# A change to a kernel

A Trainium2 kernel in Tile. Each change is traced through the code before it is run; then its result is given, and at the end why.

## The inputs

From the reference program:

~~~python
D_MODEL = 1024
BATCH = 1
SEQ = 1024
DEPTH = 2
CHUNK = 64
Q_BLOCK = 128
N_EVEN = (DEPTH + 1) // 2
N_ODD = DEPTH // 2
MLA_HEADS = 8
MLA_Q_LORA = 384
MLA_KV_LORA = 256
MLA_NOPE = 64
MLA_ROPE = 32
MLA_V = 64
SB_HEADS = 8
SB_HEAD_DIM = 64
SB_W = SB_HEADS * SB_HEAD_DIM
AB_WIDTH = MLA_HEADS * MLA_V + SB_W
AB_IN = MLA_Q_LORA + MLA_KV_LORA + MLA_ROPE + 3 * SB_W + AB_WIDTH
DIFF_HEADS = 8
DIFF_HEAD_DIM = 64
DIFF_QK = DIFF_HEADS * 2 * DIFF_HEAD_DIM
DIFF_WIDTH = DIFF_HEADS * 2 * DIFF_HEAD_DIM
DIFF_IN = 2 * DIFF_QK + 2 * DIFF_WIDTH
REL_BUCKETS = 32
REL_MAX_DIST = 128
ROPE_THETA = 10000.0
NORM_EPS = 1e-6
SUBLN_EPS = 1e-5
NEG_INF = -1e30
kernel_name = 'hybrid_mla_stickbreak_diffattn_encoder'
_drawn_inputs = setup_inputs
def setup_inputs(seed: int = 0) -> dict:
    key = jax.random.key(seed)
    ks = jax.random.split(key, 24)
    nrm = lambda k, shape, s: jax.random.normal(k, shape, jnp.float32) * s
    D = D_MODEL
    return {
        'x': nrm(ks[0], (BATCH, SEQ, D), 1.0),
        'c': nrm(ks[1], (BATCH, D), 1.0),
        'pos_offset': (jax.random.randint(ks[2], (BATCH,), 0, 64) * CHUNK).astype(jnp.int32),
        'rel_bias_table': nrm(ks[3], (REL_BUCKETS, DIFF_HEADS), 0.5),
        'ada_w': nrm(ks[4], (DEPTH, D, 3 * D), D ** -0.5),
        'ada_b': nrm(ks[5], (DEPTH, 3 * D), 0.01),
        'norm_g': 1.0 + nrm(ks[6], (DEPTH, D), 0.01),
        'final_g': 1.0 + nrm(ks[7], (D,), 0.01),
        'ab_w_in': nrm(ks[8], (N_EVEN, D, AB_IN), D ** -0.5),
        'ab_q_norm_g': 1.0 + nrm(ks[9], (N_EVEN, MLA_Q_LORA), 0.01),
        'ab_kv_norm_g': 1.0 + nrm(ks[10], (N_EVEN, MLA_KV_LORA), 0.01),
        'ab_w_uq': nrm(ks[11], (N_EVEN, MLA_Q_LORA, MLA_HEADS * (MLA_NOPE + MLA_ROPE)), MLA_Q_LORA ** -0.5),
        'ab_w_ukv': nrm(ks[12], (N_EVEN, MLA_KV_LORA, MLA_HEADS * (MLA_NOPE + MLA_V)), MLA_KV_LORA ** -0.5),
        'ab_w_out': nrm(ks[13], (N_EVEN, AB_WIDTH, D), AB_WIDTH ** -0.5),
        'dif_w_in': nrm(ks[14], (N_ODD, D, DIFF_IN), D ** -0.5),
        'dif_lam_q1': nrm(ks[15], (N_ODD, DIFF_HEAD_DIM), 0.1),
        'dif_lam_k1': nrm(ks[16], (N_ODD, DIFF_HEAD_DIM), 0.1),
        'dif_lam_q2': nrm(ks[17], (N_ODD, DIFF_HEAD_DIM), 0.1),
        'dif_lam_k2': nrm(ks[18], (N_ODD, DIFF_HEAD_DIM), 0.1),
        'dif_subln_g': 1.0 + nrm(ks[19], (N_ODD, 2 * DIFF_HEAD_DIM), 0.01),
        'dif_w_out': nrm(ks[20], (N_ODD, DIFF_WIDTH, D), DIFF_WIDTH ** -0.5),
    }
def setup_inputs(seed=0):
    import zlib
    import numpy as np
    out = dict(_drawn_inputs(seed))
    spreads = {}
    factors = {'ada_b': 4.59,
     'norm_g': 8.0,
     'final_g': 34.347,
     'ab_q_norm_g': 8.0,
     'ab_kv_norm_g': 8.0,
     'dif_lam_q1': 4.693,
     'dif_lam_k1': 6.304,
     'dif_lam_q2': 4.985,
     'dif_lam_k2': 8.0,
     'dif_subln_g': 64.0,
     'rel_bias_table': 3.043}
    for name, (base, spread) in spreads.items():
        noise = np.random.default_rng([zlib.crc32(name.encode()), seed]).standard_normal(out[name].shape)
        drawn = base * np.exp(spread * noise) if base else spread * noise
        out[name] = __import__('jax').numpy.asarray(drawn.astype(out[name].dtype))
    for name, factor in factors.items():
        out[name] = (out[name] * factor).astype(out[name].dtype)
    return out
~~~

## The kernel

This version passes the check below. Parts that the changes do not touch are left out, as marked.

~~~python
import math
from contextlib import ExitStack
import numpy as np
import concourse.bass as bass
import concourse.tile as tile
from concourse import mybir
from concourse.masks import make_identity
from concourse._compat import with_exitstack
F32 = mybir.dt.float32
F32R = mybir.dt.float32r
BF16 = mybir.dt.bfloat16
I32 = mybir.dt.int32
AF = mybir.ActivationFunctionType
ALU = mybir.AluOpType
AX = mybir.AxisListType
PSUM = bass.MemoryType.PSUM
DRAM = bass.MemoryType.DRAM
P = 128
D = 1024
S = 1024
KC = D // P
NT = S // P
NB_AB = 22
NEG = -1e30
ORDER = (4, 0, 5, 1, 6, 2, 7, 3)
LAM_INIT = 0.8 - 0.6 * math.exp(-0.3)
NREL = 1152
NZB = 4
VB0 = 2
EH = "pool"
EL = "pool"
N_FILL = (3, 3, 3, 3, 2, 2, 4, 4)
QB1 = 3
N_AHEAD = ((0, "vs", 1), (1, "zt", 2), (4, "w_st", 2), (5, "w_st", 2))
SC = "avavavvv"
LOK = lambda k, g: k in (0, 7)
WLO = ("vec", "pool")
PT1 = 3
ZB1 = 2
INV_FREQ = (
# ... lines 41 to 45 left out
BUCKET_STARTS = (
# ... lines 47 to 51 left out
def _two_pi_parts():
    rest = 2.0 * math.pi
    parts = []
    for _ in range(3):
        m, e = math.frexp(rest)
        part = math.ldexp(math.floor(m * 1024.0) / 1024.0, e)
        parts.append(part)
        rest -= part
    parts.append(rest)
    return parts
@with_exitstack
def kernel_body(ctx, tc, a, out):
    nc = tc.nc
    mm = nc.tensor.matmul
    def dma(dst, src):
        dst = dst.bitcast(F32) if dst.dtype == F32R else dst
        src = src.bitcast(F32) if src.dtype == F32R else src
        return nc.sync.dma_start(dst, src)
    const = ctx.enter_context(tc.tile_pool(name="const", bufs=1))
    wpool = ctx.enter_context(tc.tile_pool(name="wpool", bufs=2))
    rpool = ctx.enter_context(tc.tile_pool(name="rpool", bufs=16))
    dram = ctx.enter_context(tc.tile_pool(name="dram", bufs=1, space=DRAM))
    ps_s = ctx.enter_context(tc.tile_pool(name="ps_s", bufs=3, space=PSUM))
    ps_t = ctx.enter_context(tc.tile_pool(name="ps_t", bufs=2, space=PSUM))
    ps_v = ctx.enter_context(tc.tile_pool(name="ps_v", bufs=1, space=PSUM))
    ps_d = ctx.enter_context(tc.tile_pool(name="ps_d", bufs=2, space=PSUM))
    def res(name, dt=F32R):
        return rpool.tile([P, S], dt, name=name, tag="res")
    def s_bank():
        return ps_s.tile([P, 512], F32, name="sc", tag="sc")
    def t_bank():
        return ps_t.tile([P, 512], F32, name="tr", tag="tr")
    def v_bank():
        return ps_v.tile([P, 512], F32, name="pv", tag="pv")
    def d_bank():
        return ps_d.tile([P, 512], F32, name="psd", tag="psd")
    zs_d = dram.tile([4, P, S], F32, name="zs_d")
    yh_d = [dram.tile([8, P, S], F32, name=f"yh{i}_d") for i in range(2)]
    yl_d = [dram.tile([8, P, S], F32, name=f"yl{i}_d") for i in range(2)]
    cqh_d = dram.tile([3, P, S], F32, name="cqh_d")
    cql_d = dram.tile([3, P, S], F32, name="cql_d")
    ckh_d = dram.tile([2, P, S], F32, name="ckh_d")
    ckl_d = dram.tile([2, P, S], F32, name="ckl_d")
    tq_d = dram.tile([2, P, S], F32, name="tq_d")
    rq_d = dram.tile([NT, P], F32, name="rq_d")
    rkv_d = dram.tile([NT, P], F32, name="rkv_d")
    krot_d = dram.tile([P, S], F32, name="krot_d")
    xp_d = dram.tile([S, D], F32, name="xp_d")
    x1_d = dram.tile([S, D], F32, name="x1_d")
    rel_r = dram.tile([8, NREL], F32, name="rel_r")
    rel_d = dram.tile([8, 24, NREL], F32, name="rel_d")
    rin_d = dram.tile([8, NT, P], F32, name="rin_d")
    rst_d = dram.tile([8, NT, P], F32, name="rst_d")
    gate_d = dram.tile([2, D], F32, name="gate_d")
    smalls = const.tile([P, 82], F32, name="smalls")
# ... lines 107 to 109 left out
    identf = const.tile([P, P], F32, name="identf")
    make_identity(nc, identf)
    identb = const.tile([P, P], BF16, name="identb")
    make_identity(nc, identb)
    ones_sq = const.tile([P, P], F32, name="ones_sq")
    nc.gpsimd.memset(ones_sq, 1.0)
    ones = ones_sq[:, 0:1]
    mask_sb = const.tile([P, P], BF16, name="mask_sb")
# ... lines 118 to 120 left out
    mask_ch = const.tile([P, P], BF16, name="mask_ch")
    nc.gpsimd.memset(mask_ch, 0.0)
    nc.gpsimd.memset(mask_ch[0:64, 64:128], NEG)
    modc = [const.tile([P, 16], F32, name=f"modc{i}") for i in range(2)]
    gsc = [const.tile([P, 8], F32, name=f"gsc{i}") for i in range(2)]
    c_act = const.tile([P, 8], F32, name="c_act")
    neglam = const.tile([P, 1], F32, name="neglam")
    subgl = const.tile([P, 1], F32, name="subgl")
    def sub(eng, out_, x_, y_):
        return (nc.vector if eng == "vec" else nc.gpsimd).tensor_tensor(out_, x_, y_, op=ALU.subtract)
    def split(hi, lo, src, eng_hi="act", eng_lo="vec"):
        if eng_hi == "act":
            nc.scalar.copy(hi, src)
        else:
            (nc.vector if eng_hi == "vec" else nc.gpsimd).tensor_copy(hi, src)
        return sub(eng_lo, lo, src, hi.bitcast(F32))
    def wprep(src, n=1024, eng_hi="act", eng_lo="pool", alloc=None):
        st = wpool.tile([P, 1024], F32, name="w_st", tag="w_st")
        dma(st[:, :n], src)
        alloc = alloc or (lambda name: wpool.tile([P, 1024], F32R, name=name, tag=name))
        hi, lo = alloc("w_hi"), alloc("w_lo")
        split(hi[:, :n], lo[:, :n], st[:, :n], eng_hi, eng_lo)
        return hi[:, :n], lo[:, :n]
    def mm3(ps, sh, sl, mh, ml, start, stop):
        mm(ps, sh, mh, start=start, stop=False)
        mm(ps, sh, ml, start=False, stop=False)
        mm(ps, sl, mh, start=False, stop=stop)
    def dense_fm(w, rhs, evac, bank=None):
        wh, wl = (t.rearrange("p (k c) -> p k c", c=P) for t in w)
        nk = len(rhs)
        for half in range(2):
            ps = (bank or d_bank)()
            sl = slice(half * 512, half * 512 + 512)
            for k in range(nk):
                mm3(ps, wh[:, k, :], wl[:, k, :], rhs[k][0][:, sl], rhs[k][1][:, sl], k == 0, k == nk - 1)
            evac(ps, half, sl)
    def rstd_cols(pool, ss, n, scale, eps, name, extra=None):
        h, r, t = (pool.tile([P, n], F32, name=name + x, tag=name + x, bufs=2) for x in "hrt")
        if extra is None:
            nc.vector.tensor_scalar(h, ss, scale, eps, op0=ALU.mult, op1=ALU.add)
        else:
            nc.vector.scalar_tensor_tensor(t, extra, eps, extra, op0=ALU.mult, op1=ALU.mult)
            nc.vector.scalar_tensor_tensor(h, ss, scale, t, op0=ALU.mult, op1=ALU.add)
        ri = r.bitcast(I32)
        nc.vector.tensor_scalar(ri, h.bitcast(I32), 1, None, op0=ALU.logical_shift_right)
        nc.vector.tensor_scalar(ri, ri, -1, 0x5F3759DF, op0=ALU.mult, op1=ALU.add)
        nc.vector.tensor_scalar(h, h, -0.5, None, op0=ALU.mult)
        for _ in range(3):
            nc.vector.tensor_mul(t, r, r)
            nc.vector.tensor_mul(t, t, h)
            nc.vector.scalar_tensor_tensor(r, t, 1.5, r, op0=ALU.add, op1=ALU.mult)
        return r
    def row_out(pool, cols, n, dst, bank):
        tr = bank()
        nc.tensor.transpose(tr[0:n, 0:P], cols, identf)
        row = pool.tile([16, P], F32, name="row", tag="row", bufs=2)
        nc.vector.tensor_copy(row[0:n], tr[0:n, 0:P])
        dma(dst, row[0:n])
    def row_bc(src, n):
        o = src.rearrange("(o t) p -> o (t p)", o=1)
        if src.shape[0] == NT:
            return o.to_broadcast([n, S])
        return o.rearrange("o (b x) -> o b x", b=2).to_broadcast([n, 2, 256])
    def cols_bc(dg, cols, bank):
        ps = bank()
        for n in range(4):
            sl = slice(n * P, n * P + P)
            nc.vector.tensor_scalar(dg[:, sl], identf, cols[:, n:n + 1], None, op0=ALU.mult)
            mm(ps[:, sl], ones_sq, dg[:, sl], start=True, stop=True)
        return ps
    def row_sums(tile_of, nt, bank):
        ps = bank()
        for t in range(nt):
            mm(ps[:, t:t + 1], tile_of(t), ones, start=True, stop=True)
        return ps[:, 0:nt]
    def modulate(pool, hT, layer, k, sl, src, eng_hi, eng_lo):
        hf = pool.tile([P, 512], F32, name="hf", tag="hf", bufs=3)
        nc.scalar.activation(hf, src, AF.Identity, scale=gsc[layer][:, k:k + 1], bias=modc[layer][:, k:k + 1])
        return split(hT[k][0][:, sl], hT[k][1][:, sl], hf, eng_hi, eng_lo)
    def mod_finish(layer):
        nc.vector.tensor_scalar(gsc[layer], modc[layer][:, 8:16], 1.0, None, op0=ALU.add)
        nc.vector.tensor_mul(gsc[layer], gsc[layer], ng[:, layer * 8:layer * 8 + 8])
    def z_evac(z, func, scale):
        def evac(ps, half, sl):
            nc.scalar.activation(z[:, sl], ps, func, scale=scale)
            if func == AF.Sigmoid:
                nc.vector.tensor_mul(z[:, sl], z[:, sl], ps)
            else:
                nc.vector.scalar_tensor_tensor(z[:, sl], z[:, sl], 1.0, ps, op0=ALU.add, op1=ALU.mult)
        return evac
    def v_evac(vs, scale=None):
        def evac(ps, half, sl):
            if scale is None:
                nc.scalar.copy(vs[:, sl], ps)
            else:
                nc.vector.tensor_mul(vs[:, sl], ps, scale[:, sl])
        return evac
    def v_rows(vs, hi, lo, n):
        for g in range(2):
            tr = t_bank()
            for j in range(4):
                nc.tensor.transpose(tr[:, j * P:(j + 1) * P], vs[:, (4 * g + j) * P:(4 * g + j + 1) * P], identf)
            src = tr.rearrange("p (t e d) -> p t e d", t=4, e=n)
            nc.scalar.copy(hi(g), src)
            sub("vec", lo(g), src, hi(g).bitcast(F32))
    def v_pair(vs, vt):
        v_rows(vs, lambda g: vt[:, 4 * g:4 * g + 4, 0::3, :], lambda g: vt[:, 4 * g:4 * g + 4, 1:3, :], 2)
    def pieces(i):
        L = P * (i + 1)
        if i < 4:
            return [(0, L, max(256, L))]
        return [(0, 512, 512), (512, L - 512, max(256, L - 512))]
    def scores(i, pairs, mask):
        q = slice(i * P, i * P + P)
        got = []
        for lo_, n, nn in pieces(i):
            ps = s_bank()
            diag = mask is not None and lo_ <= i * P < lo_ + n
            for m, (st, mv) in enumerate(pairs):
                mm(ps[:, :nn], st[:, q], mv[:, lo_:lo_ + nn], start=m == 0, stop=not diag and m == len(pairs) - 1)
            if diag:
                mm(ps[:, i * P - lo_:i * P - lo_ + P], identb, mask, start=False, stop=True)
            got.append((ps[:, :n], slice(lo_, lo_ + n)))
        return got
    def transpose_chunk(c, pa, pb):
        tiles = []
        for j in range(c + 1):
            tr = t_bank()
            lo_ = 0 if j < c else P
            if j < c:
                nc.tensor.transpose(tr[:, 0:P], pa[:, (2 * j + 1) * P:(2 * j + 2) * P], identf)
            nc.tensor.transpose(tr[:, P:256], pb[:, (2 * j + 1) * P:(2 * j + 2) * P], identf)
            nc.tensor.transpose(tr[:, 256:384], pa[:, 2 * j * P:(2 * j + 1) * P], identf)
            nc.tensor.transpose(tr[:, 384:512], pb[:, 2 * j * P:(2 * j + 1) * P], identf)
            th = pools["pt"].tile([P, 512], F32R, name="pt_h", tag="pt_h")
            tl = pools["pt"].tile([P, 512], F32R, name="pt_l", tag="pt_l")
            if j == c:
                nc.gpsimd.memset(th[:, 0:P].bitcast(F32), 0.0)
                nc.gpsimd.memset(tl[:, 0:P].bitcast(F32), 0.0)
            split(th[:, lo_:], tl[:, lo_:], tr[:, lo_:], "act", "vec")
            tiles.append((th, tl))
        return tiles
    def pv_chunk(dst, tiles, passes):
        n = len(tiles)
        for j, tt in enumerate(tiles):
            for m in range(2):
                kb = 2 * j + 1 - m
                ps_ = passes(kb)
                for x, (st, w) in enumerate(ps_):
                    mm(dst, st, tt[w][:, m * 256:m * 256 + 256],
                       start=j == 0 and m == 0 and x == 0,
                       stop=j == n - 1 and m == 1 and x == len(ps_) - 1)
    def run_heads(weights_fn, passes, done, mid=None):
        pt = {}
        pv = None
        for idx, i in enumerate(ORDER):
            pt[i] = weights_fn(i)
            if mid is not None and idx in (3, 7):
                mid(idx // 4)
            if idx in (2, 3, 6, 7):
                c = i // 2
                b = 0 if c < 2 else 1
                if idx in (2, 6):
                    pv = v_bank()
                tiles = transpose_chunk(c, pt[2 * c], pt[2 * c + 1])
                pv_chunk(pv[:, b * 256:b * 256 + 256], tiles, passes)
                if idx in (3, 7):
                    done(pv, 0 if idx == 3 else 1)
    def w_tile(i):
        if i < 4:
            return pools["pw"].tile([P, 512], F32, name="f0", tag="f0", bufs=2)
        return pools["pw"].tile([P, 1024], F32, name="g0", tag="g0", bufs=3)
    def u_tile(i):
        if i < 4:
            return pools["pu"].tile([P, 514], F32, name="f1", tag="f1", bufs=2)
        return pools["pu"].tile([P, 1026], F32, name="g1", tag="g1", bufs=2)
    def qk_dense(w, hT, b_t, bank=None):
        a_t = pools["qk"].tile([P, S], F32R, name="qk_a", tag="qk_a")
        k_t = pools["qk"].tile([P, S], F32R, name="qk_k", tag="qk_k")
        def evac(ps, half, sl):
            split(a_t[:, sl], k_t[:, sl], ps, "act", "vec")
        dense_fm(w, hT, evac, bank)
        dma(b_t[0:64], k_t[0:64])
        dma(k_t[0:64], a_t[64:128])
        dma(a_t[64:128], a_t[0:64])
        return a_t, b_t, k_t
    def zero_lo(n, pool):
        ts = [pool.tile([P, S], F32R, name=f"qk_b{j}", tag=f"qk_b{j}", bufs=1) for j in range(n)]
        for t_ in ts:
            nc.gpsimd.memset(t_[64:128].bitcast(F32), 0.0)
        return ts
    def half_passes(vt, e):
        st = lambda kb: vt[:, kb, 2 * e:2 * e + 2, :].rearrange("p s d -> p (s d)")
        return lambda kb: [(st(kb), 0), (st(kb), 1)]
    def par_view(ap, par):
        return ap.rearrange("p (b c x) -> p c b x", b=2, c=2)[:, par]
    def halves(ap):
        return ap.rearrange("p (b x) -> p b x", b=2)
    def col(i):
        return (i // 2) % 2 * 4 + i // 4 * 2 + i % 2
    def put_y(layer, blk, par, y, keep, pool, tag_h, tag_l, bufs):
        if keep is not None:
            split(halves(keep[par][0]), halves(keep[par][1]), y, "act", "vec")
            return
        yh = pool.tile([P, 512], F32R, name="yh", tag=tag_h, bufs=bufs)
        yl = pool.tile([P, 512], F32R, name="yl", tag=tag_l, bufs=bufs)
        split(halves(yh), halves(yl), y, "act", "pool")
        dma(par_view(yh_d[layer][blk], par), halves(yh))
        dma(par_view(yl_d[layer][blk], par), halves(yl))
    def keep_y():
        return [(pools["qk"].tile([P, S], F32R, name="y_h", tag="qk_a")[:, :512],
                 pools["qk"].tile([P, S], F32R, name="y_l", tag="qk_k")[:, :512]) for _ in range(2)]
    def finish_half(pool, pv, par, e, ot):
        mine = slice(0, 64) if e == 0 else slice(64, 128)
        other = slice(64, 128) if e == 0 else slice(0, 64)
        cp = pool.tile([P, 512], F32, name="cp", tag="cp", bufs=1)
        nc.scalar.copy(cp[mine], pv[other])
        nc.vector.tensor_tensor(par_view(ot, par)[mine], halves(pv)[mine], halves(cp)[mine], op=ALU.add)
    def load_wo(layer, half, f2s, alloc, gate, eng):
        wo = {}
        for f2 in f2s:
            st = wpool.tile([P, 1024], F32, name="w_st", tag="w_st")
            dma(st, a[f"wo{layer}"][half, f2])
            st2 = st.rearrange("p (x c) -> p x c", x=2)
            for x in range(2):
                eng.tensor_tensor(st2[:, x], st2[:, x], gate, op=ALU.mult)
            hi = alloc(f"wo{layer}{half}h{f2}")
            lo = alloc(f"wo{layer}{half}l{f2}")
            split(hi, lo, st, "act", "pool")
            for x in range(2):
                wo[2 * f2 + x] = (hi[:, x * 512:x * 512 + 512], lo[:, x * 512:x * 512 + 512])
        return wo
    def load_y(layer, t, f0, n, pool=None):
        yt = []
        for src, nm in ((yh_d[layer], "hi"), (yl_d[layer], "lo")):
            if pool is None:
                y_ = wpool.tile([P, 1024], F32R, name="w_" + nm, tag="w_" + nm)
            else:
                y_ = pool.tile([P, 4 * P], F32R, name="y_" + nm, tag="y_" + nm, bufs=2)
            y_ = y_.rearrange("p (f c) -> p f c", c=P)[:, :n, :]
            dma(y_, src[f0:f0 + n, :, t * P:t * P + P].rearrange("f p c -> p f c"))
            yt.append(y_)
        return {f0 + j: (yt[0][:, j, :], yt[1][:, j, :]) for j in range(n)}
    def rows_of(y2, t, f):
        o = col(t) % 4 * P
        return {f: tuple(y_[:, o:o + P] for y_ in y2[col(t) // 4])}
    def cycle_bank():
        cyc[0] += 1
        return (s_bank, s_bank, s_bank, d_bank, d_bank)[cyc[0] % 5]()
    def out_half(ys, wo, fs, x_, xr, bank):
        ps = bank()
        for n, f in enumerate(fs):
            mm3(ps, ys[f][0], ys[f][1], wo[f][0], wo[f][1], n == 0, n == len(fs) - 1)
        nc.vector.tensor_tensor(x_, ps, xr, op=ALU.add)
    def load_gate(pool, layer, half):
        g = pool.tile([P, 512], F32, name="gate", tag="gate", bufs=1)
        dma(g, gate_d[layer:layer + 1, half * 512:half * 512 + 512].to_broadcast([P, 512]))
        return g
    def ada_sweep(pool, src, acc):
        for kk in range(KC):
            st = pool.tile([P, 2048], F32, name="ada_st", tag="ld", bufs=NLD)
            src(st, slice(kk * P, (kk + 1) * P))
            for q in range(4):
                s_, a_ = (t[:, q * 512:q * 512 + 512] for t in (st, acc))
                if kk == 0:
                    nc.vector.tensor_scalar(a_, s_, c_act[:, 0:1], None, op0=ALU.mult)
                else:
                    nc.vector.scalar_tensor_tensor(a_, s_, c_act[:, kk:kk + 1], a_, op0=ALU.mult, op1=ALU.add)
            yield kk
    def ada_cols(dst, bias, acc):
        ps = t_bank()
        for n in range(16):
            mm(ps[:, n:n + 1], acc[:, n * P:n * P + P], ones, start=True, stop=True)
        nc.vector.tensor_tensor(dst.rearrange("p (i n) -> p i n", n=8), ps[:, 0:16].rearrange("p (i n) -> p i n", n=8), bias, op=ALU.add)
    pools = {}
    cyc = [0]
    NLD = 6
    X_TAGS = [("lsq0", 1), ("lsq1", 1), ("lsq2", 1), ("zb", 2), ("zb", 2), ("lat_h", 2), ("lat_h", 2), ("lat_l", 2)]
    hT = [(res(f"h0h{k}"), res(f"h0l{k}")) for k in range(KC)]
    with tc.tile_pool(name="a0", bufs=1, reuse_waits="tile") as a0:
        sgc = a0.tile([P, 8], F32, name="sgc")
# ... lines 402 to 404 left out
        def ada_load(k):
            ada_st[k] = a0.tile([P, KC, 256], F32, name="ada_st", tag="ld", bufs=NLD)
            dma(ada_st[k].rearrange("p r c -> p (r c)"), a["ada_k"][k])
            return ada_st[k]
        xts = []
        junka = a0.tile([P, 2, D], F32, name="junka", tag="acc")
        for g in range(2):
            ss = a0.tile([P, 4], F32, name="ss", tag="ss", bufs=2)
            for j in range(4):
                t = 4 * g + j
                tag, bufs = X_TAGS[t]
                xt = a0.tile([P, D], F32, name="xt", tag=tag, bufs=bufs)
                dma(xt, a["x"][t * P:t * P + P, :])
                if j % 2:
                    junk = a0.tile([P, D], F32, name="junk", tag="junk")
# ... lines 420 to 433 left out
        def ada_block(k):
            st = ada_st[k] if k in ada_st else ada_load(k)
            ac = a0.tile([P, 256], F32, name="ack", tag="ack", bufs=2)
# ... lines 437 to 453 left out
        w3 = a0.tile([P, 2, 1024], F32R, name="w3", tag="acc")
# ... lines 455 to 464 left out
        w4 = a0.tile([P, 2, 1024], F32R, name="w4", tag="ld", bufs=NLD)
        wk = [wprep(a["w0"][19], alloc=lambda name: w4[:, 0 if name == "w_hi" else 1, :])]
        tab = a0.tile([32, 8], F32, name="tab")
        dma(tab, a["tab"])
        rows = a0.tile([8, NREL], F32, name="rows", tag="junk")
        for s3 in range(3):
            cl = slice(s3 * 384, s3 * 384 + 384)
            oh = a0.tile([32, 512], F32, name="oh", tag="hf", bufs=3)
# ... lines 473 to 477 left out
        def ada_rest():
            def src(st, r):
                dma(st[:, 0:1024], a["ada_w"][0, r, 2048:3072])
                dma(st[:, 1024:2048], a["ada_w"][1, r, 2048:3072])
            bias = adab.rearrange("p (i n) -> p i n", n=8)
            for n in range(2):
                acc = a0.tile([P, 2048], F32, name="acc", tag="acc")
                yield from ada_sweep(a0, src if n == 0 else lambda st, r: dma(st, a["ada_w"][1, r, 0:2048]), acc)
                if n == 0:
                    gt = a0.tile([P, 16], F32, name="gt")
# ... lines 488 to 492 left out
        def more(n):
            with tc.issue_after(ready.ins), tc.issue_after(behind.ins):
                for _ in range(n):
                    next(rest, None)
        def latent(nblk, w_first, gain, hi_d, lo_d, row_d, banks=None):
            tags = [("lsq0", 1), ("lsq1", 1), ("lsq2", 1)] if banks else [("zb", 2)] * 2
            sq = [a0.tile([P, S], F32, name="lsq", tag=tag, bufs=bufs) for tag, bufs in tags]
            for b in range(nblk):
                lh = a0.tile([P, S], F32R, name="lat_h", tag="lat_h", bufs=2)
                ll = a0.tile([P, S], F32R, name="lat_l", tag="lat_l", bufs=2)
                def evac(ps, half, sl):
                    nc.scalar.activation(sq[b][:, sl], ps, AF.Square)
                    nc.scalar.activation(lh[:, sl], ps, AF.Copy, scale=gain[:, b:b + 1])
                    nc.vector.scalar_tensor_tensor(ll[:, sl], ps, gain[:, b:b + 1], lh[:, sl].bitcast(F32),
                                                   op0=ALU.mult, op1=ALU.subtract)
# ... lines 508 to 520 left out
        krt = a0.tile([P, S], F32, name="krt", tag="lat_h", bufs=2)
        def kr_evac(ps, half, sl):
            nc.vector.tensor_mul(krt[:, sl], ps, cs[:, sl])
        behind = latent(3, 16, qg, cqh_d, cql_d, rq_d, first)
        with tc.issue_after(ready.ins):
            pos_i = a0.tile([P, 1], I32, name="pos_i")
            dma(pos_i, a["pos"].to_broadcast([P, 1]))
            pos_f = a0.tile([P, 1], F32, name="pos_f")
            nc.vector.tensor_copy(pos_f, pos_i)
            ar = a0.tile([P, S], F32, name="ar", tag="ld", bufs=NLD)
            dma(ar, a["arange"].to_broadcast([P, S]))
            cs = a0.tile([P, S], F32, name="cs", tag="cs")
            nred = a0.tile([P, S], F32, name="nred", tag="junk")
# ... lines 534 to 542 left out
            lamt = a0.tile([P, 4, 64], F32, name="lamt", tag="ld", bufs=NLD)
            dma(lamt.rearrange("p n d -> p (n d)"), a["lam"].to_broadcast([P, 256]))
            lj = a0.tile([P, 2, 64], F32, name="lj")
            nc.vector.tensor_mul(lj, lamt[:, 0::2, :], lamt[:, 1::2, :])
            le = a0.tile([P, 2], F32, name="le")
# ... lines 548 to 552 left out
        rqb = a0.tile([P, S], F32, name="rqb", tag="lsq2", bufs=1)
# ... lines 554 to 556 left out
        te = a0.tile([P, S], F32, name="te", tag="lsq0")
# ... lines 558 to 560 left out
        to = a0.tile([P, S], F32, name="to", tag="lsq1")
# ... lines 562 to 566 left out
        krc = a0.tile([P, S], F32, name="krc", tag="lat_l", bufs=2)
# ... lines 568 to 575 left out
        for b in range(NZB):
            z = a0.tile([P, S], F32, name="zb", tag="zb", bufs=2)
# ... lines 578 to 583 left out
    enter = lambda st, name, bufs, side="left": st.enter_context(
        tc.tile_pool(name=name, bufs=bufs, side=side, reuse_waits="tile"))
# ... lines 586 to 590 left out
    yp = enter(atb, "yp0", 2)
    mp = enter(atb, "mp", 1)
# ... lines 593 to 595 left out
    def v_tiles():
        vs = yp.tile([P, S], F32, name="vs", tag="vs", bufs=1)
        vt = yp.tile([P, NT, 4, 64], F32R, name="vt", tag="vt", bufs=VB0)
        return vs, vt
    qb = zero_lo(2, zp)
    for pr in range(4):
        ot = yp.tile([P, S], F32, name="ot", tag="ot", bufs=1)
        vs, vt = v_tiles()
# ... lines 604 to 606 left out
        zt = zp.tile([P, S], F32, name="zt", tag="zt")
        for e in range(2):
            a_t, b_t, k_t = qk[e]
            def sb_weights(i):
                L = P * (i + 1)
                u, w = u_tile(i), w_tile(i)
                nc.gpsimd.memset(u[:, L:L + 1], 1.0)
                for ps, sl in scores(i, [(a_t, k_t), (b_t, k_t)], mask_sb):
                    nc.scalar.activation(u[:, sl], ps, AF.Sigmoid, scale=-0.125)
                    nc.scalar.activation(w[:, sl], ps, AF.Sigmoid, scale=0.125)
                ur = u[:, 0:L][:, ::-1]
                nc.vector.tensor_tensor_scan(ur, ur, ur, 1.0, op0=ALU.mult, op1=ALU.bypass)
                nc.vector.tensor_mul(w[:, :L], w[:, :L], u[:, 1:L + 1])
                return w
            run_heads(sb_weights, half_passes(vt, e), lambda pv, par: finish_half(yp, pv, par, e, ot))
            if e == 0:
                qk.append(qk_dense(wprep(a["w0"][2 * pr + 1]), hT, qb[1]))
                dense_fm(wprep(a["w0"][8 + pr]), hT, z_evac(zt, AF.Sigmoid, 1.0))
        if pr < 4 - NZB:
            zm = zp.tile([P, S], F32, name="zt", tag="zt")
            dense_fm(wprep(a["w0"][12 + NZB + pr]), hT, z_evac(zm, AF.Sigmoid, 1.0))
            dma(zs_d[NZB + pr], zm)
        nc.gpsimd.tensor_mul(ot, ot, zt)
        for par in range(2):
            put_y(0, 4 + pr, par, par_view(ot, par), None, yp, "yh", "yl", 1)
    sbp.close()
    mla = ExitStack()
# ... lines 634 to 641 left out
    rkv = mp.tile([P, S], F32, name="rkv")
    dma(rkv, row_bc(rkv_d, P))
    for b in range(3):
        cq.append((res(f"cqh{b}"), res(f"cql{b}")))
# ... lines 646 to 650 left out
    kst = [(res(f"ksh{e}"), res(f"ksl{e}")) for e in range(2)]
    rr = (slice(64, 128), slice(0, 64))
    nr = (slice(0, 64), slice(64, 128))
    for half in range(2):
        sl = slice(half * 512, half * 512 + 512)
        kr_t = mp.tile([P, 512], F32, name="kr_t", tag="mq_f", bufs=2)
        dma(kr_t, krot_d[:, sl])
        for e in range(2):
            split(kst[e][0][rr[e], sl], kst[e][1][rr[e], sl], kr_t[rr[e]], "act", "pool")
    wo_alloc = lambda n: wop.tile([P, S], F32R, name=n, tag="wo")
    def rows_part(half, wo, fs, src):
        sl = slice(half * 512, half * 512 + 512)
        for t in range(NT):
            ys = load_y(0, t, fs[0], len(fs), mf)
            xr = mf.tile([P, 512], F32, name="xr", tag="xr", bufs=1)
            dma(xr, src[t * P:t * P + P, sl])
            out_half(ys, wo, fs, xr, xr, d_bank)
            dma(xp_d[t * P:t * P + P, sl], xr)
            yield
    def fill():
        for half in range(2):
            yield from rows_part(half, load_wo(0, half, (2, 3), wo_alloc, load_gate(mf, 0, half), nc.gpsimd), (4, 5, 6, 7), a["x"])
        yield from rows_part(0, wo_a, (0, 1, 2), xp_d)
    filler = fill()
    y_last = None
    def mla_prep(h):
        pr, e = divmod(h, 2)
        qh_ = qkp.tile([P, S], F32R, name="mq_h", tag="qk_a")
        ql_ = qkp.tile([P, S], F32R, name="mq_l", tag="qk_k")
        def q_evac(ps, half, sl):
            qt = mp.tile([P, 512], F32, name="mq_f", tag="mq_f", bufs=2)
            nc.vector.tensor_mul(qt, ps, tq[e][:, sl])
            split(qh_[:, sl], ql_[:, sl], qt, "act", "pool")
        def kn_evac(ps, half, sl):
            knp = mp.tile([P, 512], F32, name="kn_f", tag="mq_f", bufs=2)
            nc.vector.tensor_mul(knp, ps, rkv[:, sl])
            for e_ in range(2):
                split(kst[e_][0][nr[e_], sl], kst[e_][1][nr[e_], sl], knp[nr[e_]], "act", "pool")
        if e == 0:
            pair["wq"] = wprep(a["wuq"][pr], 768, EH, EL)
        dense_fm([w[:, e * 384:e * 384 + 384] for w in pair["wq"]], cq, q_evac)
        if e == 0:
            pair["ot"] = yp.tile([P, S], F32, name="ot", tag="ot", bufs=1)
            vs, pair["vt"] = v_tiles()
            wkv = wprep(a["wukv"][pr], 512, EH, EL)
            dense_fm([w[:, 0:256] for w in wkv], ck, v_evac(vs, rkv))
            dense_fm([w[:, 256:512] for w in wkv], ck, kn_evac)
            v_pair(vs, pair["vt"])
            pair["zt"] = mf.tile([P, S], F32, name="zt", tag="zt", bufs=1)
            dma(pair["zt"], zs_d[pr])
        return qh_, ql_
    pair = {}
    prep = mla_prep(0)
    for h in range(8):
        pr, e = divmod(h, 2)
        qh_, ql_ = prep
        vt, ot, zt = pair["vt"], pair["ot"], pair["zt"]
        if h == 6:
            wo_a = load_wo(0, 0, (0, 1), res, load_gate(mf, 0, 0), nc.gpsimd)
        if h == 7:
            y_last = keep_y()
        kh_, kl_ = kst[e]
        lst = mp.tile([P, NT], F32, name="lst", tag="lst", bufs=2)
        lst2 = mp.tile([P, 4], F32, name="lst2", tag="lst2", bufs=2)
        def mla_weights(i):
            w = w_tile(i)
            st = mp.tile([P, 3], F32, name="st", tag="st", bufs=4)
            got = scores(i, [(qh_, kh_), (qh_, kl_), (ql_, kh_)], mask_ch)
            for n, (ps, sl) in enumerate(got):
                nc.vector.reduce_max(st[:, n:n + 1], ps, axis=AX.X)
            if i < 4:
                nc.vector.tensor_scalar(st[:, 2:3], st[:, 0:1], -mscale, None, op0=ALU.mult)
            else:
                nc.vector.tensor_scalar(st[:, 2:3], st[:, 0:1], st[:, 1:2], -mscale, op0=ALU.max, op1=ALU.mult)
            c1, c2 = col(i), col(i) // 4 * 2 + i % 2
            for n, (ps, sl) in enumerate(got):
                nc.scalar.activation(w[:, sl], ps, AF.Exp, scale=mscale, bias=st[:, 2:3],
                                     accum_out=lst[:, c1:c1 + 1] if n == 0 else lst2[:, c2:c2 + 1])
            return w
        def mla_mid(par):
            c1 = slice(4 * par, 4 * par + 4)
            rl = mp.tile([P, 4], F32, name="rl", tag="rl", bufs=2)
            nc.vector.tensor_tensor(lst[:, 4 * par + 2:4 * par + 4], lst[:, 4 * par + 2:4 * par + 4],
                                    lst2[:, 2 * par:2 * par + 2], op=ALU.add)
            nc.vector.reciprocal(rl, lst[:, c1])
            row_out(mp, rl, 4, rin_d[h, c1], t_bank)
            rb = mp.tile([P, 512], F32, name="rb", tag="rb", bufs=1)
            dma(halves(rb)[nr[e]], row_bc(rin_d[h, c1], 64))
            z_ = par_view(zt, par)
            nc.gpsimd.tensor_tensor(z_[nr[e]], halves(rb)[nr[e]], z_[nr[e]], op=ALU.mult)
        def mla_done(pv, par):
            finish_half(yp, pv, par, e, ot)
            if e == 1:
                z_, o_ = par_view(zt, par), par_view(ot, par)
                nc.vector.tensor_tensor(o_, o_, z_, op=ALU.mult)
                put_y(0, pr, par, o_, y_last, yp, "yh", "yl", 1)
        run_heads(mla_weights, half_passes(vt, e), mla_done, mla_mid)
        if h < 7:
            prep = mla_prep(h + 1)
        for _ in range(N_FILL[h]):
            next(filler)
    next(filler, None)
    wo_b = load_wo(0, 1, (0, 1), wo_alloc, load_gate(mf, 0, 1), nc.gpsimd)
    hT = [(res(f"h1h{k}"), res(f"h1l{k}")) for k in range(KC)]
    mla.close()
    atb.close()
    with tc.tile_pool(name="c0", bufs=1, reuse_waits="tile") as c0:
        xr_of = lambda: c0.tile([P, D], F32, name="xr", tag="xr", bufs=2)
        junk = c0.tile([P, D], F32, name="junk")
        xr2 = [xr_of() for _ in range(2)]
        xs = {t: c0.tile([P, D], F32, name=f"x1_{t}") for t in (0, 1, 4, 5, 2, 3, 6, 7)}
        ssq = [c0.tile([P, 4], F32, name=f"ss{g}") for g in range(2)]
        for t in (0, 1, 4, 5, 2, 3, 6, 7):
            ys = load_y(0, t, 0, 3)
            ys.update(rows_of(y_last, t, 3))
            if t < 2:
                xr = wpool.tile([P, 1024], F32, name="w_st", tag="w_st")
            elif t in (4, 5):
                xr = xr2[t - 4]
            else:
                xr = xr_of()
            dma(xr, xp_d[t * P:t * P + P, :])
            for wo, fs, sl in ((wo_b, (0, 1, 2, 3), slice(512, 1024)), (wo_a, (3,), slice(0, 512))):
                out_half(ys, wo, fs, xs[t][:, sl], xr[:, sl], cycle_bank)
            dma(x1_d[t * P:t * P + P, :], xs[t])
            nc.scalar.activation(junk, xs[t], AF.Square, accum_out=ssq[t // 4][:, t % 4:t % 4 + 1])
            if t not in (3, 7):
                continue
            g = t // 4
            rs = rstd_cols(c0, ssq[g], 4, 1.0 / D, 1e-6, "rd")
            for j in range(4):
                nc.vector.tensor_scalar(xs[4 * g + j], xs[4 * g + j], rs[:, j:j + 1], None, op0=ALU.mult)
            for k in range(KC):
                tr = t_bank()
                for j in range(4):
                    nc.tensor.transpose(tr[:, j * P:(j + 1) * P], xs[4 * g + j][:, k * P:(k + 1) * P], identf)
                modulate(c0, hT, 1, k, slice(g * 512, g * 512 + 512), tr, "vec", "pool" if k % 2 else "vec")
# ... lines 788 to 794 left out
    pools["pt"] = enter(db, "pt1", PT1)
    yp = enter(db, "yp1", 1)
    qb = zero_lo(QB1, qkp)
    nq = 0
    for h in range(8):
        bank = s_bank if h == 0 else d_bank
        comps = []
        for c in range(2):
            comps.append(qk_dense(wprep(a["w1"][2 * h + c]), hT, qb[nq % QB1], bank))
            nq += 1
            if c == 0:
                vs = yp.tile([P, S], F32, name="vs", tag="vs")
                dense_fm(wprep(a["wv1"][h]), hT, v_evac(vs), bank)
                zt = yp.tile([P, S], F32, name="zt", tag="zt", bufs=ZB1)
                dense_fm(wprep(a["w1"][16 + h]), hT, z_evac(zt, AF.Tanh, 0.5), bank)
        v_t = yp.tile([P, NT, 2, 128], F32R, name="v_t", tag="v_t")
        v_rows(vs, lambda g: v_t[:, 4 * g:4 * g + 4, 0:1, :], lambda g: v_t[:, 4 * g:4 * g + 4, 1:2, :], 1)
        tz = yp.tile([P, S], F32, name="tz", tag="tz")
        rel = rel_d[h]
        dma(tz, bass.AP(tensor=rel.tensor, offset=rel.offset + 127, ap=[[NREL - 16, 8], [NREL - 1, 16], [1, S]]))
        nc.gpsimd.memset(tz[0:64, 960:1024], NEG)
        lst = yp.tile([P, NT], F32, name="lst", tag="lst", bufs=2)
        lst2 = yp.tile([P, 4], F32, name="lst2", tag="lst2", bufs=2)
        fin = []
        def diff_weights(i):
            L = P * (i + 1)
            st = yp.tile([P, 10], F32, name="st", tag="st", bufs=4)
# ... lines 822 to 840 left out
        rb = yp.tile([P, S], F32, name="rb", tag="rb")
# ... lines 842 to 859 left out
        def diff_done(pv, par):
            ov = yp.tile([P, 512], F32, name="ov", tag="ov", bufs=2)
            nc.scalar.copy(ov, pv)
            sq = yp.tile([P, 512], F32, name="sq", tag="sq", bufs=2)
            nc.scalar.activation(sq, ov, AF.Square)
            z_ = par_view(zt, par)
            nc.vector.scalar_tensor_tensor(z_, halves(ov), subgl, z_, op0=ALU.mult, op1=ALU.mult)
            fin.append(sq)
            if par == 1 and h < 7:
                diff_finish((0, 1))
# ... lines 870 to 872 left out
    wo = [load_wo(1, half, range(4), res, load_gate(yp, 1, half), nc.vector) for half in range(2)]
    order = (0, 1, 4, 5, 2, 3, 6, 7)
    ahead = {}
    for t, tag, bufs in N_AHEAD:
        ys = load_y(1, t, 0, 6)
        xa = ahead[t] = (wpool if tag == "w_st" else yp).tile([P, D], F32, name="xa", tag=tag, bufs=bufs)
# ... lines 879 to 883 left out
    with tc.tile_pool(name="e0", bufs=1, reuse_waits="tile") as e0:
        fg = e0.tile([P, D], F32, name="fg")
        dma(fg, a["final_g"].to_broadcast([P, D]))
        for t in order:
# ... lines 888 to 892 left out
            else:
                xr = wpool.tile([P, 1024], F32, name="w_st", tag="w_st")
                dma(xr, x1_d[t * P:t * P + P, :])
            xn = e0.tile([P, D], F32, name="xn", tag="xn", bufs=3)
# ... lines 897 to 899 left out
            junk = e0.tile([P, D], F32, name="junk", tag="junk", bufs=1)
            ss = e0.tile([P, 1], F32, name="ss", tag="ss", bufs=2)
# ... lines 902 to 908 left out
    def blk(w):
        k = w.shape[0] // P
        return w.reshape(k, P, w.shape[1]).transpose(1, 0, 2).reshape(P, -1)
    def wo_blk(w):
        return w.reshape(4, 2, P, 2, 512).transpose(3, 0, 2, 1, 4).reshape(2, 4, P, 1024)
    def cols(v):
        return v.reshape(-1, P).T
    w = f["ab_w_in"][0]
    cq, ckv, kr, qs, ks, vs, z = np.split(w, [384, 640, 672, 1184, 1696, 2208], axis=1)
# ... lines 918 to 944 left out
    for (s, b), (e, _) in zip(starts[:-1], starts[1:]):
# ... lines 946 to 966 left out
def kernel(**inputs):
# ... lines 968 to 972 left out
    for name, arr in arrays.items():
        aps[name] = nc.dram_tensor(f"in_{name}_dram", arr.shape, mybir.dt.from_np(arr.dtype), kind="ExternalInput").ap()
    out = nc.dram_tensor("out_0_dram", (S, D), F32, kind="ExternalOutput").ap()
# ... lines 976 to 980 left out
~~~

## The check

Each version is built for the chip and then run in the instruction-level simulator with its race detector on. The run must end, and the outputs must be finite and agree with the reference within bounds. A version can fail by a data race, a semaphore race, a deadlock, NaN or inf, wrong values, a read of memory that it has not written, or a refusal by the build. The simulator fills memory that was never written with NaN and refuses most reads of bytes that still belong to an earlier tile. Tile gives a tile its slot at its first write; tiles of one tag take their slots in the order in which the code first writes them, while other ready work may be reordered; a deadlock over slots is found when the kernel is built.

## Change 1, to the kernel above

~~~diff
--- before.py
+++ after.py
@@ -23,6 +23,7 @@
 NB_AB = 22
 NEG = -1e30
 ORDER = (4, 0, 5, 1, 6, 2, 7, 3)
+ORDER_SEQ = (0, 2, 1, 3, 4, 6, 5, 7)
 LAM_INIT = 0.8 - 0.6 * math.exp(-0.3)
 NREL = 1152
 NZB = 4
@@ -154,8 +155,8 @@
             for k in range(nk):
                 mm3(ps, wh[:, k, :], wl[:, k, :], rhs[k][0][:, sl], rhs[k][1][:, sl], k == 0, k == nk - 1)
             evac(ps, half, sl)
-    def rstd_cols(pool, ss, n, scale, eps, name, extra=None):
-        h, r, t = (pool.tile([P, n], F32, name=name + x, tag=name + x, bufs=2) for x in "hrt")
+    def rstd_cols(pool, ss, n, scale, eps, name, extra=None, bufs=2):
+        h, r, t = (pool.tile([P, n], F32, name=name + x, tag=name + x, bufs=bufs) for x in "hrt")
         if extra is None:
             nc.vector.tensor_scalar(h, ss, scale, eps, op0=ALU.mult, op1=ALU.add)
         else:
@@ -193,8 +194,8 @@
         for t in range(nt):
             mm(ps[:, t:t + 1], tile_of(t), ones, start=True, stop=True)
         return ps[:, 0:nt]
-    def modulate(pool, hT, layer, k, sl, src, eng_hi, eng_lo):
-        hf = pool.tile([P, 512], F32, name="hf", tag="hf", bufs=3)
+    def modulate(pool, hT, layer, k, sl, src, eng_hi, eng_lo, tag="hf", bufs=3):
+        hf = pool.tile([P, 512], F32, name="hf", tag=tag, bufs=bufs)
         nc.scalar.activation(hf, src, AF.Identity, scale=gsc[layer][:, k:k + 1], bias=modc[layer][:, k:k + 1])
         return split(hT[k][0][:, sl], hT[k][1][:, sl], hf, eng_hi, eng_lo)
     def mod_finish(layer):
@@ -270,16 +271,16 @@
                     mm(dst, st, tt[w][:, m * 256:m * 256 + 256],
                        start=j == 0 and m == 0 and x == 0,
                        stop=j == n - 1 and m == 1 and x == len(ps_) - 1)
-    def run_heads(weights_fn, passes, done, mid=None):
+    def run_heads(weights_fn, passes, done, mid=None, seq=False):
         pt = {}
         pv = None
-        for idx, i in enumerate(ORDER):
+        for idx, i in enumerate(ORDER_SEQ if seq else ORDER):
             pt[i] = weights_fn(i)
             if mid is not None and idx in (3, 7):
                 mid(idx // 4)
             if idx in (2, 3, 6, 7):
                 c = i // 2
-                b = 0 if c < 2 else 1
+                b = c % 2 if seq else c // 2
                 if idx in (2, 6):
                     pv = v_bank()
                 tiles = transpose_chunk(c, pt[2 * c], pt[2 * c + 1])
@@ -312,12 +313,14 @@
     def half_passes(vt, e):
         st = lambda kb: vt[:, kb, 2 * e:2 * e + 2, :].rearrange("p s d -> p (s d)")
         return lambda kb: [(st(kb), 0), (st(kb), 1)]
-    def par_view(ap, par):
+    def par_view(ap, par, seq=False):
+        if seq:
+            return halves(ap[:, 512 * par:512 * par + 512])
         return ap.rearrange("p (b c x) -> p c b x", b=2, c=2)[:, par]
     def halves(ap):
         return ap.rearrange("p (b x) -> p b x", b=2)
-    def col(i):
-        return (i // 2) % 2 * 4 + i // 4 * 2 + i % 2
+    def col(i, seq=False):
+        return i if seq else (i // 2) % 2 * 4 + i // 4 * 2 + i % 2
     def put_y(layer, blk, par, y, keep, pool, tag_h, tag_l, bufs):
         if keep is not None:
             split(halves(keep[par][0]), halves(keep[par][1]), y, "act", "vec")
@@ -330,12 +333,12 @@
     def keep_y():
         return [(pools["qk"].tile([P, S], F32R, name="y_h", tag="qk_a")[:, :512],
                  pools["qk"].tile([P, S], F32R, name="y_l", tag="qk_k")[:, :512]) for _ in range(2)]
-    def finish_half(pool, pv, par, e, ot):
+    def finish_half(pool, pv, par, e, ot, seq=False):
         mine = slice(0, 64) if e == 0 else slice(64, 128)
         other = slice(64, 128) if e == 0 else slice(0, 64)
         cp = pool.tile([P, 512], F32, name="cp", tag="cp", bufs=1)
         nc.scalar.copy(cp[mine], pv[other])
-        nc.vector.tensor_tensor(par_view(ot, par)[mine], halves(pv)[mine], halves(cp)[mine], op=ALU.add)
+        nc.vector.tensor_tensor(par_view(ot, par, seq)[mine], halves(pv)[mine], halves(cp)[mine], op=ALU.add)
     def load_wo(layer, half, f2s, alloc, gate, eng):
         wo = {}
         for f2 in f2s:
@@ -361,9 +364,9 @@
             dma(y_, src[f0:f0 + n, :, t * P:t * P + P].rearrange("f p c -> p f c"))
             yt.append(y_)
         return {f0 + j: (yt[0][:, j, :], yt[1][:, j, :]) for j in range(n)}
-    def rows_of(y2, t, f):
-        o = col(t) % 4 * P
-        return {f: tuple(y_[:, o:o + P] for y_ in y2[col(t) // 4])}
+    def rows_of(y2, t, f, seq=False):
+        o = col(t, seq) % 4 * P
+        return {f: tuple(y_[:, o:o + P] for y_ in y2[col(t, seq) // 4])}
     def cycle_bank():
         cyc[0] += 1
         return (s_bank, s_bank, s_bank, d_bank, d_bank)[cyc[0] % 5]()
@@ -639,7 +642,7 @@
         ck.append((res(f"ckh{b}"), res(f"ckl{b}")))
         dma(ck[b][0], ckh_d[b])
         dma(ck[b][1], ckl_d[b])
-    rkv = mp.tile([P, S], F32, name="rkv")
+    rkv = mp.tile([P, S], F32, name="rkv", tag="rkv")
     dma(rkv, row_bc(rkv_d, P))
     for b in range(3):
         cq.append((res(f"cqh{b}"), res(f"cql{b}")))
@@ -710,6 +713,7 @@
         if h == 7:
             y_last = keep_y()
         kh_, kl_ = kst[e]
+        seq = h == 7
         lst = mp.tile([P, NT], F32, name="lst", tag="lst", bufs=2)
         lst2 = mp.tile([P, 4], F32, name="lst2", tag="lst2", bufs=2)
         def mla_weights(i):
@@ -722,7 +726,8 @@
                 nc.vector.tensor_scalar(st[:, 2:3], st[:, 0:1], -mscale, None, op0=ALU.mult)
             else:
                 nc.vector.tensor_scalar(st[:, 2:3], st[:, 0:1], st[:, 1:2], -mscale, op0=ALU.max, op1=ALU.mult)
-            c1, c2 = col(i), col(i) // 4 * 2 + i % 2
+            c1 = col(i, seq)
+            c2 = i - 4 if seq else c1 // 4 * 2 + i % 2
             for n, (ps, sl) in enumerate(got):
                 nc.scalar.activation(w[:, sl], ps, AF.Exp, scale=mscale, bias=st[:, 2:3],
                                      accum_out=lst[:, c1:c1 + 1] if n == 0 else lst2[:, c2:c2 + 1])
@@ -730,21 +735,24 @@
         def mla_mid(par):
             c1 = slice(4 * par, 4 * par + 4)
             rl = mp.tile([P, 4], F32, name="rl", tag="rl", bufs=2)
-            nc.vector.tensor_tensor(lst[:, 4 * par + 2:4 * par + 4], lst[:, 4 * par + 2:4 * par + 4],
-                                    lst2[:, 2 * par:2 * par + 2], op=ALU.add)
+            if not seq:
+                nc.vector.tensor_tensor(lst[:, 4 * par + 2:4 * par + 4], lst[:, 4 * par + 2:4 * par + 4],
+                                        lst2[:, 2 * par:2 * par + 2], op=ALU.add)
+            elif par == 1:
+                nc.vector.tensor_tensor(lst[:, 4:8], lst[:, 4:8], lst2, op=ALU.add)
             nc.vector.reciprocal(rl, lst[:, c1])
             row_out(mp, rl, 4, rin_d[h, c1], t_bank)
             rb = mp.tile([P, 512], F32, name="rb", tag="rb", bufs=1)
             dma(halves(rb)[nr[e]], row_bc(rin_d[h, c1], 64))
-            z_ = par_view(zt, par)
+            z_ = par_view(zt, par, seq)
             nc.gpsimd.tensor_tensor(z_[nr[e]], halves(rb)[nr[e]], z_[nr[e]], op=ALU.mult)
         def mla_done(pv, par):
-            finish_half(yp, pv, par, e, ot)
+            finish_half(yp, pv, par, e, ot, seq)
             if e == 1:
-                z_, o_ = par_view(zt, par), par_view(ot, par)
+                z_, o_ = par_view(zt, par, seq), par_view(ot, par, seq)
                 nc.vector.tensor_tensor(o_, o_, z_, op=ALU.mult)
                 put_y(0, pr, par, o_, y_last, yp, "yh", "yl", 1)
-        run_heads(mla_weights, half_passes(vt, e), mla_done, mla_mid)
+        run_heads(mla_weights, half_passes(vt, e), mla_done, mla_mid, seq)
         if h < 7:
             prep = mla_prep(h + 1)
         for _ in range(N_FILL[h]):
@@ -752,39 +760,42 @@
     next(filler, None)
     wo_b = load_wo(0, 1, (0, 1), wo_alloc, load_gate(mf, 0, 1), nc.gpsimd)
     hT = [(res(f"h1h{k}"), res(f"h1l{k}")) for k in range(KC)]
+    xs = {}
+    ssq = [mp.tile([P, 4], F32, name=f"ss{g}") for g in range(2)]
+    def e_row(t, junk, bank):
+        ys = load_y(0, t, 0, 3)
+        ys.update(rows_of(y_last, t, 3, True))
+        dma(xs[t], xp_d[t * P:t * P + P, :])
+        for wo, fs, sl in ((wo_b, (0, 1, 2, 3), slice(512, 1024)), (wo_a, (3,), slice(0, 512))):
+            out_half(ys, wo, fs, xs[t][:, sl], xs[t][:, sl], bank)
+        dma(x1_d[t * P:t * P + P, :], xs[t])
+        nc.scalar.activation(junk, xs[t], AF.Square, accum_out=ssq[t // 4][:, t % 4:t % 4 + 1])
+    def e_group(g, bank, *hf):
+        rs = rstd_cols(hf[0], ssq[g], 4, 1.0 / D, 1e-6, "rd", bufs=1)
+        for j in range(4):
+            nc.vector.tensor_scalar(xs[4 * g + j], xs[4 * g + j], rs[:, j:j + 1], None, op0=ALU.mult)
+        for k in range(KC):
+            tr = bank()
+            for j in range(4):
+                nc.tensor.transpose(tr[:, j * P:(j + 1) * P], xs[4 * g + j][:, k * P:(k + 1) * P], identf)
+            modulate(hf[0], hT, 1, k, slice(g * 512, g * 512 + 512), tr, "vec", "pool" if k % 2 else "vec", *hf[1:])
+    xs[0] = yp.tile([P, D], F32, name="x1_0", tag="vs", bufs=1)
+    xv = yp.tile([P, 2, D], F32, name="x1_v", tag="vt", bufs=VB0)
+    xs[1], xs[2] = xv[:, 0, :], xv[:, 1, :]
+    xs[3] = mp.tile([P, D], F32, name="x1_3", tag="rkv")
+    junk = wpool.tile([P, 1024], F32, name="junk", tag="w_st")
+    for t in range(4):
+        e_row(t, junk, d_bank)
+    e_group(0, d_bank, mp, "mq_f", 2)
     mla.close()
     atb.close()
     with tc.tile_pool(name="c0", bufs=1, reuse_waits="tile") as c0:
-        xr_of = lambda: c0.tile([P, D], F32, name="xr", tag="xr", bufs=2)
         junk = c0.tile([P, D], F32, name="junk")
-        xr2 = [xr_of() for _ in range(2)]
-        xs = {t: c0.tile([P, D], F32, name=f"x1_{t}") for t in (0, 1, 4, 5, 2, 3, 6, 7)}
-        ssq = [c0.tile([P, 4], F32, name=f"ss{g}") for g in range(2)]
-        for t in (0, 1, 4, 5, 2, 3, 6, 7):
-            ys = load_y(0, t, 0, 3)
-            ys.update(rows_of(y_last, t, 3))
-            if t < 2:
-                xr = wpool.tile([P, 1024], F32, name="w_st", tag="w_st")
-            elif t in (4, 5):
-                xr = xr2[t - 4]
-            else:
-                xr = xr_of()
-            dma(xr, xp_d[t * P:t * P + P, :])
-            for wo, fs, sl in ((wo_b, (0, 1, 2, 3), slice(512, 1024)), (wo_a, (3,), slice(0, 512))):
-                out_half(ys, wo, fs, xs[t][:, sl], xr[:, sl], cycle_bank)
-            dma(x1_d[t * P:t * P + P, :], xs[t])
-            nc.scalar.activation(junk, xs[t], AF.Square, accum_out=ssq[t // 4][:, t % 4:t % 4 + 1])
-            if t not in (3, 7):
-                continue
-            g = t // 4
-            rs = rstd_cols(c0, ssq[g], 4, 1.0 / D, 1e-6, "rd")
-            for j in range(4):
-                nc.vector.tensor_scalar(xs[4 * g + j], xs[4 * g + j], rs[:, j:j + 1], None, op0=ALU.mult)
-            for k in range(KC):
-                tr = t_bank()
-                for j in range(4):
-                    nc.tensor.transpose(tr[:, j * P:(j + 1) * P], xs[4 * g + j][:, k * P:(k + 1) * P], identf)
-                modulate(c0, hT, 1, k, slice(g * 512, g * 512 + 512), tr, "vec", "pool" if k % 2 else "vec")
+        for t in range(4, 8):
+            xs[t] = c0.tile([P, D], F32, name=f"x1_{t}")
+        for t in range(4, 8):
+            e_row(t, junk, cycle_bank)
+        e_group(1, t_bank, c0)
     at0.close()
     at1 = ExitStack()
     pools["qk"] = enter(at1, "qk1", QB1, "right")
~~~

### Trace

1. The hunks, in order.
 - `ORDER_SEQ = (0, 2, 1, 3, 4, 6, 5, 7)` is added.
 - `rstd_cols` gains `bufs`; `modulate` gains `tag` and `bufs`.
 - `run_heads` gains `seq`, which selects the order and `b`, the 256-column half of the `pv` bank.
 - `par_view`, `col`, `finish_half` and `rows_of` gain `seq`.
 - `rkv` gets the explicit tag "rkv".
 - Head 7 sets `seq`, changing the indices into `lst`, `lst2`, `zt` and `ot`.
 - Rows 0..3 and the first group of layer 1's `hT` move ahead of `mla.close()`, into slots of tags "vs", "vt", "rkv", "mq_f", "w_st" and PSUM tag "psd". Rows 4..7 stay in `c0`.

2. Chunk bookkeeping in `run_heads` with `seq`. Index 2 gives i=1, c=0, b=0; index 3 gives i=3, c=1, b=1; index 6 gives i=5, c=2, b=0; index 7 gives i=7, c=3, b=1. At index 2 `pt` holds 0, 2, 1; at index 3 it also holds 3; at index 6 it holds 4, 6, 5. Every key read exists. For the old order, `b = c // 2` gives 0, 0, 1, 1 for c = 0, 1, 2, 3, the same as `0 if c < 2 else 1`.

3. Do the columns agree? `done(pv, 0)` at index 3 holds query blocks 0..3, and `par_view(ap, 0, True)` is columns 0..511 seen as two 256-wide halves, so c=0 and c=1 land in natural place. Parity 1 holds blocks 4..7 and columns 512..1023. `zt` and `ot` are stored in natural token order, so head 6's strided view and head 7's straight view address the same layout. `rows_of(y_last, t, 3, True)` takes `y2[t // 4]` at offset `t % 4 * P`, which matches what `put_y` keeps.

4. Do the softmax sums agree? For head 7, `c1 = i`. Blocks 0..3 have one piece each, so `lst2` is not touched and the negative `c2` is never used. Blocks 4..7 put their second piece in `lst2[:, 0..3]`. `mla_mid(0)` takes columns 0..3 with no addition; `mla_mid(1)` adds all of `lst2` to `lst[:, 4:8]`, after i=7 has been issued. All four columns of `lst2` are written by then. The values are right.

5. How many weight tiles are live at once? `w_tile(i)` for i<4 is `tag="f0", bufs=2`, and for i>=4 `tag="g0", bufs=3`; the diff changes neither.
 - Old order, 4, 0, 5, 1: tag f0 holds 0 and 1, and chunk 0 consumes both at index 3. Two slots suffice. The second round holds 2 and 3, likewise.
 - New order, first trips: i=0 takes f0 slot A, i=2 takes slot B, and i=1 asks for a third f0 tile before any `transpose_chunk` has been written. Chunk 0 comes after `weights_fn(1)`.
 - New order, later: 4, 6, 5 fill the three g0 slots, and chunk 2 at index 6 frees 4 and 5 before i=7 writes. That part closes.

6. Can slot A or B free itself before tile 1 is first written, by reordering? Tile 0's only reader is in `transpose_chunk(0, pt[0], pt[1])`. With j = c = 0 the first instruction on the new `tr` bank is `nc.tensor.transpose(tr[:, P:256], pb[...])`, where `pb` is tile 1. The read of tile 0, `nc.tensor.transpose(tr[:, 256:384], pa[...])`, follows into the same PSUM bank. Both are TensorE writes to one PSUM tile, and for such a pair Tile's bank tracking keeps queue order. That order also matters physically: the Trainium skill's PSUM page states that a write with `first_mm` clears bits over the whole 2 KiB bank, so same-bank TensorE writes are not freely exchangeable. Tile 0's read therefore sits behind a read of tile 1, tile 1's first write waits for a slot, and slot A waits for tile 0's read. Only a scheduler that hoisted the second transpose over the first would escape.

7. Can slot B (tile 2) be freed instead? Its readers are in `transpose_chunk(1, pt[2], pt[3])`. Their `tr` tiles carry tag "tr" and are first written after chunk 0's `tr`, which begins with tile 1. In addition, at j=1 tile 2's block is transposed after tile 3's, and tile 3 is an f0 tile first written after tile 1. No release comes from there. The cycle is: tile 1's exp write, an f0 slot, the read of tile 0 or 2, the transpose of tile 1, tile 1's exp write.

8. The moved rows. Do the borrowed slots have the right sizes and owners? `xs[0]` is [P, 1024] F32 in "vs" (bufs 1), whose last `vs` is read by `v_pair` in `mla_prep(6)`. `xv` is [P, 2, 1024], 8 KiB, equal to `vt`'s [P, 8, 4, 64]; two slots exist. `xs[3]` takes "rkv", last read by `kn_evac` of pair 3. `xp_d` is complete: `N_FILL` sums to 24 = 3 x 8 rows and the last `next(filler, None)` ends the generator. `xs[t]` is filled by DMA before `out_half` adds in place. These close.

9. `hT` slots. `rpool` has 16 slots of tag "res", and the sixteen `h1` tiles need them all. `wo_a`'s hi and lo tiles for f 2 and 3 are also "res" and are read by `e_row` for t up to 7. Fourteen `h1` tiles, k = 0..6, can be written in `e_group(0)`. The splits for k=7 wait until row 7's `out_half` has run, which is later in the code. Its `hf` then stays in "mq_f" of pool `mp` past `mla.close()`. Row 7 needs `x1_7` in `c0`, which may lie over that slot, and this could be a second cycle. In the old code `hf` lived in `c0` itself, so this overlap could not arise. The addresses depend on lines left out (586 to 590, 593 to 595, 634 to 641), so this stays possible only.

10. PSUM in the moved part: `e_group(0, d_bank, ...)` writes four transposes per bank and `modulate` reads once. A `tr` bank is released after the activation into `hf`, not after the split, so "psd" is not held by the stalled k=7. `cycle_bank` for rows 4..7 is not blocked by it.

11. Weighing. Indices, sums and layouts agree, so wrong values and uninitialised reads are not indicated. Two places threaten the slot graph: the f0 cycle of step 5, which follows from printed lines with three live tiles against two slots, and the `hT`/`mq_f` overlap of step 9, which rests on unseen addresses. The first is met earlier, at head 7's third block, and holds unless same-bank transposes are reordered. The forecast is a deadlock over slots, found when the kernel is built.

Verdict before the run: it deadlocks (chance of passing: 17 in 100).

### Result

The version deadlocked.

~~~text
DeadlockException: Deadlock detected!
Tile f0_7562 (needed by I-7571, InstActivation from kernel.py::732) is waiting for a slot of tag 'f0' (without tag= or offset=, a tile's tag is its name) of pool 'pw0' (bufs=2); all of that tag's slots are held by f0_7542, f0_7552.
Tile sc_7646 (needed by I-7647, InstMatmult from kernel.py::241) is waiting for a slot of tag 'sc' (without tag= or offset=, a tile's tag is its name) of pool 'ps_s' (bufs=3); all of that tag's slots are held by sc_7564, sc_7589, sc_7642.
Tile w_hi_8005 (needed by I-8006, InstDMACopy from kernel.py::70) is waiting for a slot of tag 'w_hi' (without tag= or offset=, a tile's tag is its name) of pool 'wpool' (bufs=2); all of that tag's slots are held by w_hi_7953, w_hi_7979.
Tile w_lo_8007 (needed by I-8008, InstDMACopy from kernel.py::70) is waiting for a slot of tag 'w_lo' (without tag= or offset=, a tile's tag is its name) of pool 'wpool' (bufs=2); all of that tag's slots are held by w_lo_7955, w_lo_7981.
If the tiles on a line above must be live at the same time, raise bufs= for their tag or give some of them another tag.
  line 987, in kernel: with tile.TileContext(nc, schedule_with_timeline_sim=True) as tc:
~~~

## Trying a fix

Step 5 found it: f0_7542 and f0_7552 are blocks 0 and 2 in both f0 slots, and f0_7562 is block 1. Giving block 2 a g0 slot supplies the third. Separately, `ssq[1]` is first written after `mp` closes; it moves to `c0`.

~~~diff
--- before.py
+++ after.py
@@ -718,5 +718,5 @@
         lst2 = mp.tile([P, 4], F32, name="lst2", tag="lst2", bufs=2)
         def mla_weights(i):
-            w = w_tile(i)
+            w = w_tile(4 if seq and i == 2 else i)
             st = mp.tile([P, 3], F32, name="st", tag="st", bufs=4)
             got = scores(i, [(qh_, kh_), (qh_, kl_), (ql_, kh_)], mask_ch)
@@ -762,5 +762,5 @@
     hT = [(res(f"h1h{k}"), res(f"h1l{k}")) for k in range(KC)]
     xs = {}
-    ssq = [mp.tile([P, 4], F32, name=f"ss{g}") for g in range(2)]
+    ssq = [mp.tile([P, 4], F32, name="ss0")]
     def e_row(t, junk, bank):
         ys = load_y(0, t, 0, 3)
@@ -792,4 +792,5 @@
     with tc.tile_pool(name="c0", bufs=1, reuse_waits="tile") as c0:
         junk = c0.tile([P, D], F32, name="junk")
+        ssq.append(c0.tile([P, 4], F32, name="ss1"))
         for t in range(4, 8):
             xs[t] = c0.tile([P, D], F32, name=f"x1_{t}")
~~~

Blocks 0 and 1 fill f0, chunk 0 frees them for block 3, and chunk 1 returns block 2's g0 slot before block 5 needs it beside 4 and 6. No pool gains a large tile; `c0` gains four columns. The hidden risk is step 9: the k=7 `hf` in "mq_f" waits for row 7, and a `c0` tile over that slot would deadlock. Unseen pool addresses decide it; passing is more likely than not. Chance of passing: 66 in 100.

The patched version passed the check.

The run bears out that block 2 in a "g0" slot removes the deadlock: the patched version builds and passes in the simulator, with `ORDER_SEQ` and the moved rows kept; it was not run on a chip. Block 2, which writes 384 columns, now takes a 1024-column slot in place of a 512-column one, and block 5 may have to wait for that slot. Moving `ssq[1]` was not tested alone, so that hunk is unproven. On `hf`, "waits for row 7" is inexact: its reading split waits. Nor would every `c0` tile over that slot deadlock: only one that the matmuls reading `wo_a` in row 7's `out_half` have to wait for would close the cycle.

## Why change 1 failed

A third live tile of a two-slot tag needs a release that does not depend on that tile. The rule comes from the code and the message. Before the change, `ORDER` kept it: among the blocks below 4 it pairs 0 with 1 and 2 with 3, and each pair's chunk is read before the next pair needs the slots.

On a chip. The build stops while the instructions are being ordered, so no program exists and nothing reaches a chip.

The trace in hindsight. Step 5 decided it, and steps 6 and 7 closed both ways out. One supporting remark in step 6 is false of these transposes: "same-bank TensorE writes are not freely exchangeable", rested on `first_mm` clearing, which matters only where a group accumulates. The Trainium skill's PSUM page says four transposes packed into one bank, all with flag 0x1, are fine because nothing accumulates; the printed order of the two transposes carries the step.

Step 9's count holds on the printed lines: 16 slots less 2 for `wo_a` leave 14. Its second cycle rested on unseen addresses. The patched version keeps the k=7 `hf` in "mq_f" and row 7 in `c0`, and it passed, so that cycle does not arise there.

To carry over. When a change moves a tile's first write or last read, count, at each first write, the live tiles per tag against `bufs`; where they exceed it, check that some holder can be released without waiting for the tile being written.
